# A change to a kernel

A Trainium2 kernel in raw Bass. Each change is traced through the code before it is run; then its result is given, and at the end why.

## The inputs

From the reference program:

~~~python
D_MODEL = 1024
BATCH = 1
SEQ = 256
DEPTH = 2
GRID_W = 64
CTX_LEN = 256
HEAD_DIM = 64
BLK = 128
WINDOW = 128
ROPE_THETA = 10000.0
EPS = 1e-6
NEG = -1e30
N_HEADS_A = 8
N_KV_A = 2
GROUP_A = N_HEADS_A // N_KV_A
N_HEADS_B = 8
N_KV_B = 2
GROUP_B = N_HEADS_B // N_KV_B
QA_W = N_HEADS_A * HEAD_DIM
KVA_W = N_KV_A * HEAD_DIM
QB_W = N_HEADS_B * HEAD_DIM
KVB_W = N_KV_B * HEAD_DIM
IN_AB = QA_W + 2 * KVA_W + QB_W + 2 * KVB_W
AB_SPLITS = (QA_W, QA_W + KVA_W, QA_W + 2 * KVA_W, QA_W + 2 * KVA_W + QB_W, QA_W + 2 * KVA_W + QB_W + KVB_W)
MIX_AB = QA_W + QB_W
N_HEADS_C = 8
DV_C = 2 * HEAD_DIM
IN_C = 3 * N_HEADS_C * DV_C
MIX_C = N_HEADS_C * DV_C
N_GROUPS = 4
EXPERTS_PER_GROUP = 8
N_EXPERTS = N_GROUPS * EXPERTS_PER_GROUP
TOP_K = 2
D_EXPERT = 512
N_EVEN = (DEPTH + 1) // 2
N_ODD = DEPTH // 2
NSA_HEADS = 8
NSA_KV_GROUPS = 2
NSA_HEAD_DIM = 64
NSA_BRANCHES = 3
CMP_BLOCK = 32
CMP_STRIDE = 16
CMP_HIDDEN = 256
SEL_BLOCK = 64
N_SELECT = 16
N_LOCAL = 2
MLA_HEADS = 8
def setup_inputs(seed=0):
    out = dict(first_inputs(seed))
    for name, value in second_inputs(seed + 1).items():
        if name != "x":
            out[name + "_2"] = value
    return out
def setup_inputs(seed=0):
    import zlib
    import numpy as np
    out = dict(_drawn_inputs(seed))
    spreads = {}
    factors = {'norm_mix': 3.235,
     'qn_a': 8.0,
     'kn_a': 8.0,
     'sink_a': 8.0,
     'qn_b': 8.0,
     'kn_b': 8.0,
     'qn_c': 6.568,
     'kn_c': 6.87,
     'lam_c': 2.722,
     'b_group': 5.61,
     'b_expert': 8.0,
     'cmp_pos_k_2': 7.8,
     'mla_q_norm_2': 8.0,
     'mla_kv_norm_2': 3.194,
     'nsa_out_norm_2': 4.353,
     'mla_out_norm_2': 4.192,
     'mlp_norm_2': 2.843}
    for name, (base, spread) in spreads.items():
        noise = np.random.default_rng([zlib.crc32(name.encode()), seed]).standard_normal(out[name].shape)
        drawn = base * np.exp(spread * noise) if base else spread * noise
        out[name] = __import__('jax').numpy.asarray(drawn.astype(out[name].dtype))
    for name, factor in factors.items():
        out[name] = (out[name] * factor).astype(out[name].dtype)
    return out
~~~

## The kernel

This version passes the check below. Parts that the changes do not touch are left out, as marked.

~~~python
from contextlib import ExitStack, contextmanager
import numpy as np
import concourse.bass as bass
from concourse import mybir
P = 128
D = 1024
KB = D // P
DEPTH = 2
SEQ = 256
CTX = 256
TOK = SEQ + CTX
HD = 64
# ... lines 13 to 20 left out
SCALE = HD ** -0.5
MLA_D = 96
MLA_SCALE = MLA_D ** -0.5
# ... lines 24 to 43 left out
EXPERT_LAPS = [(PAIRS - 1 - n) // 2 for n in LEAD_PAIRS]
# ... lines 45 to 63 left out
    at, out = 0, {}
    for name, width in spec:
# ... lines 66 to 68 left out
def constants():
    c = {}
    part = np.arange(P)
# ... lines 72 to 77 left out
    rows, cols = np.repeat(np.arange(4, dtype=np.float32), 64), np.tile(np.arange(64, dtype=np.float32), 4)
# ... lines 79 to 89 left out
    keep = np.concatenate([(end[None] <= q[t][:, None]) for t in range(2)], 1)
# ... lines 91 to 106 left out
        self.places, self.at, self.count, self.user = EARLY_PLACES, 0, 0, {}
    def resize(self, size):
        self.places, self.at = list(range(size)), 0
    def take(self):
        slot = self.places[self.at % len(self.places)]
        before = self.user.get(slot)
# ... lines 113 to 117 left out
    def __init__(self, sem, unit=1):
        self.sem, self.unit, self.n, self.laps = sem, unit, 0, []
# ... lines 120 to 127 left out
    def next(self, more=1):
        self.n += more
        return self.value()
# ... lines 131 to 142 left out
def build(nc, t):
# ... lines 144 to 148 left out
    with ctx:
        def sb(name, shape, dt=f32):
            return ctx.enter_context(nc.sbuf_tensor(name, shape, dt))
        def sem(name):
            return ctx.enter_context(nc.semaphore(name))
# ... lines 154 to 156 left out
        hT = sb("hT", [P, KB, TOK])
        hX = hT[:, 0:4, :].rearrange("p a (b n) -> p (a b) n", n=SEQ)
        gate = sb("gate", [P, 2, 2, D])
        rows = sb("rows", [P, 4, D])
        arena = sb("arena", [P, 18432])
        psum = ctx.enter_context(nc.psum_tensor("psum", [P, 8, 512], f32))
        def pa(name, at=0, width=None):
            o, w = par_at[name]
            return par[:, o + at:o + at + (width or w - at)]
        def co(name, at=0, width=None):
            o, w = con_at[name]
            return con[:, o + at:o + at + (width or w - at)]
# ... lines 169 to 187 left out
        sumsq = sb("sumsq", [P, 3, 8])
# ... lines 189 to 191 left out
        nbias, psums, esink, rden, mx = (sb(n, [P, 4, 8]) for n in ("nbias", "psums", "esink", "rden", "mx"))
# ... lines 193 to 198 left out
        probs = arena[:, 12288:14336].rearrange("p (b n) -> p b n", b=2)
        probsT = arena[:, 14336:16384].rearrange("p (b n) -> p b n", b=2)
# ... lines 201 to 207 left out
        oA = rows
# ... lines 209 to 251 left out
        PR = arena[:, 0:2 * IN2].rearrange("p (t n) -> p t n", t=2)
# ... lines 253 to 258 left out
        vBD = arena[:, 9152:9664].rearrange("p (h n) -> p h n", h=8)
# ... lines 260 to 272 left out
        gs = spare[:, 3392:3440].rearrange("p (t n) -> p t n", t=2)
# ... lines 274 to 280 left out
        G_ATTN, G_Q, G_KV, G_MIX, G_MLP = 0, 16, 20, 22, 38
# ... lines 282 to 299 left out
        params_in, consts_in, x_in, out_done = (sem(n) for n in ("params_in", "consts_in", "x_in", "out_done"))
        first_in = sem("first_in")
        zeroed = sem("zeroed")
        loaded = [sem(f"loaded{i}") for i in range(23)]
        used = sem("used")
        mm_v, v_free = sem("mm_v"), sem("v_free")
        mm_a, a_free = sem("mm_a"), sem("a_free")
        v_step, a_step, p_step = sem("v_step"), sem("a_step"), sem("p_step")
        c_ready, mod_row = sem("c_ready"), sem("mod_row")
        x_tile = sem("x_tile")
        x_ready, ss_ready, rs_done, xn_ready, gain_ready = (sem(n) for n in ("x_ready", "ss_ready", "rs_done", "xn_ready", "gain_ready"))
        hs_ready, hs_done, rows_ready = sem("hs_ready"), sem("hs_done"), sem("rows_ready")
        att_s, att_m, att_e, att_t, att_tv, att_ta, att_pv, att_o = (
            sem(n) for n in ("att_s", "att_m", "att_e", "att_t", "att_tv", "att_ta", "att_pv", "att_o"))
        ab_scored, ab_biased, ab_exp, ab_inverse, ab_spread, ab_copied, ab_turned, ab_tv, ab_ta, ab_pv, ab_out = (
            sem("ab_" + n) for n in ("scored", "biased", "exp", "inverse", "spread", "copied", "turned", "tv", "ta", "pv", "out"))
        c_scored, c_biased, c_exp, c_mixed, c_turned, c_ta, c_pv, c_out = (
            sem("c_" + n) for n in ("scored", "biased", "exp", "mixed", "turned", "ta", "pv", "out"))
# ... lines 318 to 323 stand in the diff
        x_fetched = [sem(f"x_fetched{b}") for b in range(2)]
        c_normed, c_squared, c_rooted, c_last = (sem("c_" + n) for n in ("normed", "squared", "rooted", "last"))
        value_product, value_sum, value_copied, value_made = (sem("value_" + n) for n in ("product", "sum", "copied", "made"))
        hrow_ready = sem("hrow_ready")
        x_half, route_ready, columns_stored, columns_in = sem("x_half"), sem("route_ready"), sem("columns_stored"), sem("columns_in")
        gate_columns, gate_turned, gate_taken, gate_stored = (
            sem("gate_" + n) for n in ("columns", "turned", "taken", "stored"))
        gate_in = [sem(f"gate_in{w}") for w in range(2)]
        kv_turned = sem("kv_turned")
        half_in, half_ready, half_used, relu_done, sums_ready = (sem(n) for n in ("half_in", "half_ready", "half_used", "relu_done", "sums_ready"))
        o_turned, o_taken, mix_ready, mix_done = (sem(n) for n in ("o_turned", "o_taken", "mix_ready", "mix_done"))
        rounds_ready = sem("rounds_ready")
        late = [{n: sem(f"late_{n}{l}") for n in ("loaded", "free", "product", "v", "a", "step", "round", "added")} for l in range(2)]
# ... lines 337 to 346 left out
        def steps_ab():
            out = []
            for tile in (2, 3, 0, 1):
                nk = 512 if tile >= 2 else 256
                wide = 512 // nk
                for kind in range(2):
                    for j in range(4 // wide):
                        out.append(dict(tile=tile, nk=nk, wide=wide, kind=kind, pair=j * wide, kv=2 * kind + j * wide // 2,
                                        first=j == 0, last=j == 4 // wide - 1, unit=len(out), head=2 * j * wide))
# ... lines 356 to 361 left out
        AB_WIDE = sum(g["nk"] == 512 for g in AB_STEPS)
        ADDS = [[(2, 0), (3, 0), (2, 1), (3, 1), (0, 0), (1, 0), (0, 1), (1, 1)], [(0, 0), (1, 0), (0, 1), (1, 1)]]
        C_STEPS = [(tile, h) for tile in range(2) for h in range(8)]
        def groups_2():
            out = []
            for m in (0, 1):
                nk = P * (m + 1)
                def half(x, h):
                    return x[64 * (h % 2):64 * (h % 2) + 64]
                q = [half(qT2, h)[:, h // 2, P * m:P * m + P] for h in range(8)]
# ... lines 372 to 378 stand in the diff
                        hs = list(range(h0, h0 + 1024 // nk))[:8]
                        g = dict(nk=nk, heads=hs, mask=(P * m, co("causal")), sink=None, dv=HD)
                        if kind != "mla":
# ... lines 382 to 395 stand in the diff
              dict(norm=[(0, 2, 1), (4, 4, 2)], v=(128, 128, 0), q=(256, 2, 4), k=(0, 0)),
              dict(norm=[(0, 4, 2), (4, 2, 3)], v=(384, 128, 128), q=(0, 2, 6), k=(256, 2))]
        def turn_bank(l, j):
            return 4 if j == 3 else 2 * ((11 * l + 9 + j // 2) % 2) + j % 2
        def score_at(g, u):
            half = len(g["heads"]) // 2
            return 512 * (u // half) + g["nk"] * (u % half) if g.get("parted") else g["nk"] * u
        def width(g):
            return g["nk"] * len(g["heads"])
# ... lines 405 to 408 left out
        def _(pool):
# ... lines 410 to 415 left out
            ss, hs, step = Tally(ss_ready), Tally(hs_ready), Tally(p_step)
# ... lines 417 to 421 left out
            def rsqrt_rows(nt):
                pool.wait_ge(ss_ready, ss.next())
                rsqrt(rstd[:, 0, 0:nt], sumsq[:, 0, 0:nt], D).then_inc(rs_done, 1)
            def rsqrt_half(r):
                pool.wait_ge(ss_ready, ss.next())
                rsqrt(rstd[:, 0, 2 * r:2 * r + 2], sumsq[:, 0, 2 * r:2 * r + 2], D).then_inc(rs_done, 1)
            def rsqrt_heads(jobs, n, width=8):
                for j in range(jobs):
                    pool.wait_ge(hs_ready, hs.next())
                    b = 1 + (hs.n - 1) % 2
                    rsqrt(rstd[:, b, 0:width], sumsq[:, b, 0:width], n).then_inc(hs_done, 1)
# ... lines 433 to 436 left out
            def mixes(l):
                for m in range(2):
                    pool.wait_ge(mix_ready, 2 * l + m + 1)
# ... lines 440 to 445 stand in the diff
                pool.wait_ge(c_out, 4 * q + 4)
                squares = blank[:, 0:512].rearrange("p (h n) -> p h n", h=4)
# ... lines 448 to 492 left out
            rsqrt_heads(2 * 2 + 2 * 4, HD)
# ... lines 494 to 498 left out
            for l in range(DEPTH):
                rsqrt_rows(2)
# ... lines 501 to 506 stand in the diff
                pool.wait_ge(ss_ready, ss.next())
                rsqrt(rstd[:, 0, m:m + 1], sumsq[:, 0, m:m + 1], D).then_inc(rs_done, 1)
        @block.scalar
        def _(act):
# ... lines 511 to 518 left out
            def so_far(sem):
                return own.setdefault(sem.name, Tally(sem)).next()
# ... lines 521 to 565 left out
            def norm(n, which, tiles):
                act.wait_ge(gain_ready, n + 1)
                for r in (1, 0)[2 - len(tiles) // 2:]:
                    cols = slice(SEQ * (len(tiles) // 2 - 1 - r), SEQ * (len(tiles) // 2 - r))
                    for k in (2, 6):
# ... lines 571 to 573 left out
                        for j in range(2):
                            inst = act.activation(dst[:, k + j, cols], bank[:, SEQ * j:SEQ * j + SEQ], ACT.Identity,
                                                  bias=modT[n // 2][:, 24 * which + k + j, r:r + 1], scale=gain[:, which, k + j, r:r + 1])
                        inst.then_inc(a_free, 1)
                        act.wait_ge(a_free, so_far(a_free))
            def norm2(g):
                for m in range(2):
                    act.wait_ge(mm_a, jobs.next())
                    bank = next_bank()
                    for j in range(4):
                        inst = act.activation(hT[:, 4 + j, P * m:P * m + P], bank[:, P * j:P * j + P], ACT.Copy, scale=g2[:, g + 4 + j:g + 5 + j])
# ... lines 585 to 596 stand in the diff
                    act.wait_ge(mm_a, jobs.next())
                    bank = next_bank()
                    for b in range(3):
                        g = G_Q + 2 * l + b if b < 2 else G_KV + l
                        inst = act.activation(cqT[:, b, P * m:P * m + P], bank[:, P * b:P * b + P], ACT.Copy, scale=g2[:, g:g + 1])
                    inst.then_inc(a_free, 1)
                def query_T(m):
                    act.wait_ge(mm_a, jobs.next())
                    act.activation(qT2[:, :, P * m:P * m + P], next_bank().rearrange("p (h n) -> p h n", h=4), ACT.Copy).then_inc(a_free, 1)
                def up_T(dst, m):
                    for j in range(2):
                        act.wait_ge(mm_a, jobs.next())
                        bank = next_bank()
                        act.activation(dst[0:MLA_D, 4 * j:4 * j + 4, P * m:P * m + P],
                                       bank[0:MLA_D, :].rearrange("p (h n) -> p h n", h=4), ACT.Copy).then_inc(a_free, 1)
                def keys_T(which, m):
                    act.wait_ge(mm_a, jobs.next())
                    act.activation(kSD[:, which, :, P * m:P * m + P], next_bank()[:, 0:256].rearrange("p (g n) -> p g n", g=2), ACT.Copy).then_inc(a_free, 1)
# ... lines 615 to 666 left out
            def heads_c():
                for c in range(4):
                    for tile in range(4) if c >= 2 else (2, 3):
# ... lines 670 to 673 left out
                        if c < 2:
                            cols = slice(P * (tile - 2), P * (tile - 2) + P)
                            act.activation(qC[:, 4 * c:4 * c + 4, cols], bank, ACT.Copy).then_inc(a_free, 1)
                            act.wait_ge(a_free, so_far(a_free))
                        else:
                            act.activation(kT[:, 4 * c - 8:4 * c - 4, P * tile:P * tile + P], bank, ACT.Copy).then_inc(a_free, 1)
                            act.wait_ge(a_free, so_far(a_free))
            def values_c():
# ... lines 682 to 688 stand in the diff
                    s = psum[:, 2 * (b % 2):2 * (b % 2) + 2, :].rearrange("p a n -> p (a n)")
                    if g["sink"] is not None:
                        act.activation(esink[:, b, 0:heads], mx[:, b, 0:heads], ACT.Exp)
                    for u in range(heads):
                        at = score_at(g, u)
                        inst = act.activation(probs[:, b % 2, nk * u:nk * u + nk], s[:, at:at + nk], ACT.Exp,
                                              bias=nbias[:, b, u:u + 1], scale=g["scale"], accum_out=psums[:, b, u:u + 1])
# ... lines 696 to 701 stand in the diff
                        act.activation(probsT[:, (turned.n - 1) % 2, 512:1024], psum[:, 5, :], ACT.Copy).then_inc(att_ta, 1)
                        act.wait_ge(att_ta, so_far(att_ta))
# ... lines 704 to 711 stand in the diff
                    act.wait_ge(ab_biased, n + 1)
                    nk, heads = g["nk"], 2 * g["wide"]
                    s = flat(2 * (n % 2))
                    if not g["kind"]:
                        act.activation(esink[:, b, 0:heads], mx[:, b, 0:heads], ACT.Exp)
                    for u in range(heads):
                        inst = act.activation(probs_ab[b][:, nk * u:nk * u + nk], s[:, nk * u:nk * u + nk], ACT.Exp,
                                              bias=nbias[:, b, u:u + 1], accum_out=psums[:, b, u:u + 1])
                    inst.then_inc(ab_exp, 1)
                def evac(n):
                    if AB_STEPS[n]["nk"] == 512:
                        act.wait_ge(ab_turned, n + 1)
                        act.activation(probsT[:, n % 2, 512:1024], psum[:, 5, :], ACT.Copy).then_inc(ab_ta, 1)
# ... lines 725 to 741 left out
            def attention_c():
                def exps(n):
                    b = n % 4
                    act.wait_ge(c_biased, n + 1)
                    for u in range(2):
                        inst = act.activation(probs_c[b][:, 512 * u:512 * u + 512], psum[:, 2 * (n % 2) + u, :], ACT.Exp,
                                              bias=nbias[:, b, u:u + 1], accum_out=psums[:, b, u:u + 1])
                    inst.then_inc(c_exp, 1)
# ... lines 750 to 768 left out
            def outputs_T(nt, gains=None):
                for k in range(1, KB, 2):
                    act.wait_ge(mm_a, jobs.next())
                    bank = next_bank()
                    scale = 1.0 if gains is None else gains[:, 0:1]
# ... lines 774 to 906 left out
            chunks.n += 4
            moe(1)
# ... lines 909 to 915 stand in the diff
                mlp()
                chunks.n += 32
            final_squares()
        @block.vector
        def _(dve):
            jobs, chunks = Tally(mm_v), Tally(used)
            heads_done, norms_done = Tally(hs_done), Tally(rs_done)
            scored, expd, turned, valued = Tally(att_s), Tally(att_e), Tally(att_t), Tally(att_pv)
# ... lines 924 to 926 left out
            def so_far(sem):
                return own.setdefault(sem.name, Tally(sem)).next()
# ... lines 929 to 943 left out
                dve.tensor_scalar(nsink[:, :], pa("sink"), -1.0, None, ALU.mult)
# ... lines 945 to 1050 left out
            def heads_ab():
                for j in range(12):
# ... lines 1053 to 1063 left out
                    keep = None
                    if b["v"]:
                        s0, w, d0 = b["v"]
                        keep = (vA[:, tile, d0:d0 + w], s0)
# ... lines 1068 to 1135 left out
            def attention(l, groups):
                def maxima(g):
                    dve.wait_ge(att_s, scored.next())
                    b, nk, heads = (scored.n - 1) % 4, g["nk"], len(g["heads"])
# ... lines 1140 to 1146 left out
                    if g["mask"]:
                        at, m = g["mask"]
                        w = m.shape[-1]
                        if g.get("parted"):
                            part = s[:, :, :, at:at + w]
                            m = m[:, None, None, :].to_broadcast([P, 2, heads // 2, w])
                        else:
                            part = s[:, :, at:at + w]
                            m = m[:, None, :].to_broadcast([P, heads, w])
                        dve.tensor_tensor(part, part, m, ALU.add).then_inc(v_step, 1)
# ... lines 1157 to 1159 left out
                    if g["sink"] is None:
                        dve.tensor_scalar(nbias[:, b, 0:heads], mx[:, b, 0:heads], -g["scale"], None, ALU.mult).then_inc(att_m, 1)
                        dve.wait_ge(att_m, so_far(att_m))
                    else:
                        h = g["sink"]
                        dve.scalar_tensor_tensor(nbias[:, b, 0:heads], mx[:, b, 0:heads], -g["scale"], nsink[:, h:h + heads], ALU.mult, ALU.min).then_inc(v_step, 1)
# ... lines 1166 to 1168 left out
                def evac(g):
                    dve.wait_ge(att_t, turned.next())
# ... lines 1171 to 1223 stand in the diff
                    dve.wait_ge(ab_scored, n + 1)
                    nk, heads = g["nk"], 2 * g["wide"]
                    s = flat(2 * (n % 2)).rearrange("p (u n) -> p u n", u=heads)
                    if g["kind"]:
                        dve.tensor_reduce(nbias[:, b, 0:heads], s, AX, ALU.max, negate=True).then_inc(ab_biased, 1)
                        return
                    if g["tile"] >= 2:
                        at = P if g["tile"] == 2 else 0
                        part = s[:, :, CTX + at:CTX + at + P]
                        m = co("window", at=SEQ * (g["tile"] - 2) + at, width=P)
                        dve.tensor_tensor(part, part, m[:, None, :].to_broadcast([P, heads, P]), ALU.add).then_inc(v_step, 1)
                        dve.wait_ge(v_step, so_far(v_step))
                    dve.tensor_reduce(mx[:, b, 0:heads], s, AX, ALU.max, negate=True).then_inc(v_step, 1)
                    dve.wait_ge(v_step, so_far(v_step))
                    sink = nsink[:, g["head"]:g["head"] + heads].rearrange("p (t s) -> p s t", s=2)
                    top, bias = (x[:, b, 0:heads].rearrange("p (s t) -> p s t", s=2) for x in (mx, nbias))
                    dve.tensor_tensor(bias, top, sink, ALU.min).then_inc(v_step, 1)
                    dve.wait_ge(v_step, so_far(v_step))
                    dve.tensor_tensor(top, bias, sink, ALU.subtract).then_inc(ab_biased, 1)
                def inverse(n):
# ... lines 1244 to 1246 left out
                    den = psums[:, b, 0:heads]
# ... lines 1248 to 1259 left out
                def finish(g):
                    dve.wait_ge(ab_copied, g["unit"] + 1)
                    dve.wait_ge(ab_pv, g["unit"] + 1)
                    cols = slice(P * g["tile"], P * g["tile"] + P)
                    dve.tensor_tensor(hT[:, 4 * g["kind"]:4 * g["kind"] + 4, cols], psum[:, 6, :].rearrange("p (k n) -> p k n", k=4),
                                      inv_rows.rearrange("p (k n) -> p k n", k=4), ALU.mult).then_inc(ab_out, 1)
# ... lines 1266 to 1278 left out
            def attention_c():
                def maxima(n):
                    dve.wait_ge(c_scored, n + 1)
                    s = flat(2 * (n % 2)).rearrange("p (u n) -> p u n", u=2)
                    dve.tensor_reduce(nbias[:, n % 4, 0:2], s, AX, ALU.max, negate=True).then_inc(c_biased, 1)
# ... lines 1284 to 1293 left out
                last = len(C_STEPS)
# ... lines 1295 to 1517 left out
            def moe(l):
# ... lines 1519 to 1653 left out
                add_pair(ADDS[l], last=True)
                dve.memset(mark[:, 0:1], 0.0).then_inc(x_ready, 1)
                dve.wait_ge(x_ready, so_far(x_ready))
            def scaled_T(dst, bank, g):
                return dve.tensor_tensor(dst, bank.rearrange("p (k n) -> p k n", k=4), g2[:, g:g + 4, None].to_broadcast([P, 4, P]), ALU.mult)
            def row_T(m, g):
                dve.wait_ge(mm_v, jobs.next())
                scaled_T(hT[:, 0:4, P * m:P * m + P], next_bank(), g).then_inc(v_free, 1)
# ... lines 1662 to 1668 stand in the diff
                dve.wait_ge(mix_done, 2 * l + 2)
                for h in range(2):
# ... lines 1671 to 1695 left out
            def project2(l):
# ... lines 1697 to 1717 left out
                def latent(m):
                    kept(m, LATENT)
                    q, kv, kr = (PR[:, m, at:at + n] for at, n in ((CQ2, 256), (CKV2, P), (KR2, 32)))
# ... lines 1721 to 1735 left out
                def query_up(m):
# ... lines 1737 to 1743 left out
                    part = q.rearrange("p (h n) -> p h n", h=8)[:, :, HD:MLA_D]
# ... lines 1745 to 1753 left out
                def kv_up(m):
                    k = k_rows[m].rearrange("p (h n) -> p h n", h=8)
                    for j in range(2):
                        kv = taken(m and j, 1).rearrange("p (h n) -> p h n", h=4)
# ... lines 1758 to 1794 left out
            def compress():
# ... lines 1796 to 1804 left out
                dve.wait_ge(v_free, so_far(v_free))
                dve.wait_ge(mm_v, jobs.next())
# ... lines 1807 to 1814 stand in the diff
                    inst.then_inc(v_step, 1)
                    dve.wait_ge(v_step, so_far(v_step))
# ... lines 1817 to 1940 left out
        def _(pe):
# ... lines 1942 to 1946 left out
            expd, tv, ta = Tally(att_e), Tally(att_tv), Tally(att_ta)
# ... lines 1948 to 2038 left out
            def raw_T(m, c):
# ... lines 2040 to 2043 left out
                def turn():
                    pe.wait_ge(*((x_tile, 9 + m) if c else (x_half, m + 1)))
                    pe.wait_ge(free, need)
                    for k in range(4):
                        inst = transpose(bank[:, P * k:P * k + P], X[:, 2 + m, 512 * c + P * k:512 * c + P * k + P])
                    inst.then_inc(mm_v if c else mm_a, 1)
                return turn
            def columns512(w, m, last, tokens=hT, meanwhile=None):
                turn = raw_T(*meanwhile) if meanwhile else None
# ... lines 2053 to 2061 left out
            def value_products():
# ... lines 2063 to 2071 left out
                def first(p, banks):
# ... lines 2073 to 2099 left out
            def heads(blocks, tiles_of, turn, modulate=False, context_behind=None, behind=None):
# ... lines 2101 to 2126 left out
                if behind:
                    first, rest = behind()
# ... lines 2129 to 2161 left out
                    inst = transpose(bank[:, P * j:P * j + P], R[b][:, P * j:P * j + P])
                inst.then_inc(mm_a, 1)
# ... lines 2164 to 2174 stand in the diff
                    if h:
                        pe.wait_ge(o_taken, 4 * l + 4)
                    for m in range(2):
                        for c in range(2):
                            pe.wait_ge(v_free, v_done.value(back=3))
                            bank = v_bank()
                            for i in range(4):
                                inst = pe.matmul(bank, hT[:, 4 * h + i, P * m:P * m + P], w[c][:, i, :], start=i == 0, stop=i == 3)
                            inst.then_inc(used if m else mm_v, 1)
# ... lines 2184 to 2189 stand in the diff
                pe.wait_ge(a_free, a_done.value())
                base = att_n[0]
                att_n[0] += len(groups)
                def scores(n):
                    g = groups[n]
                    if base + n >= 2:
                        pe.wait_ge(att_e, base + n - 1)
                    s = psum[:, 2 * ((base + n) % 2):2 * ((base + n) % 2) + 2, :].rearrange("p a n -> p (a n)")
                    order = range(len(g["scores"]))
                    if g.get("parted"):
                        order = [u for pair in zip(order[:len(order) // 2], order[len(order) // 2:]) for u in pair]
                    for u in order:
                        q, k = g["scores"][u]
                        at = score_at(g, u)
# ... lines 2204 to 2210 stand in the diff
                    p = probs[:, (base + n) % 2, :]
                    for b in range(width(groups[n]) // P):
                        inst = transpose(psum[:, 4 + b // 4, P * (b % 4):P * (b % 4) + P], p[:, P * b:P * b + P])
                    inst.then_inc(att_t, 1)
                def values(n):
# ... lines 2216 to 2243 stand in the diff
                pe.wait_ge(a_free, a_done.value())
                def half(x, s):
                    return x[64 * s:64 * s + 64]
                def scores(n):
                    g = AB_STEPS[n]
                    nk, cols = g["nk"], slice(P * g["tile"], P * g["tile"] + P)
                    if n >= 2:
                        pe.wait_ge(ab_exp, n - 1)
                    for t in range(g["wide"]):
                        for s in range(2):
                            inst = pe.matmul(psum[:, 2 * (n % 2) + s, nk * t:nk * t + nk], half(qT, s)[:, 4 * g["kind"] + g["pair"] + t, cols],
                                             half(kD, s)[:, g["kv"], 0:nk], start=True, stop=True)
                    inst.then_inc(ab_scored, 1)
# ... lines 2257 to 2269 left out
                def turn(n):
                    pe.wait_ge(ab_exp, n + 1)
                    if n:
                        evacuated(n)
                    p = probs_ab[n % 4]
                    for b in range(8):
                        inst = transpose(psum[:, 4 + b // 4, P * (b % 4):P * (b % 4) + P], p[:, P * b:P * b + P])
                    inst.then_inc(ab_turned, 1)
                def values(n):
# ... lines 2279 to 2283 left out
                    pT = probsT[:, n % 2, :].rearrange("p (s t b n) -> p s t b n", s=2, t=wide, b=blocks)
# ... lines 2285 to 2302 left out
            def attention_c():
                pe.wait_ge(value_made, 7)
                pe.wait_ge(a_free, a_done.value())
                def scores(n):
                    tile, h = C_STEPS[n]
                    if n >= 2:
                        pe.wait_ge(c_exp, n - 1)
                    for s in range(2):
                        x = slice(64 * s, 64 * s + 64)
                        inst = pe.matmul(psum[:, 2 * (n % 2) + s, :], qC[x, h, P * tile:P * tile + P], kT[x, h, :], start=True, stop=True)
                    inst.then_inc(c_scored, 1)
                def turn(n):
                    pe.wait_ge(c_mixed, n + 1)
                    if n >= 2:
                        pe.wait_ge(c_ta, n - 1)
                    for b in range(4):
                        inst = transpose(psum[:, 4 + n % 2, P * b:P * b + P], probs_c[n % 4][:, P * b:P * b + P])
                    inst.then_inc(c_turned, 1)
# ... lines 2321 to 2340 left out
            def output(tiles):
# ... lines 2342 to 2429 left out
            def moe(l):
# ... lines 2431 to 2439 left out
                if l:
# ... lines 2441 to 2444 left out
                    def part(m, c):
# ... lines 2446 to 2584 left out
            def turn(parts):
                pe.wait_ge(rows_ready, rws.next())
                for part in parts:
                    pe.wait_ge(a_free, a_done.value(back=3))
                    bank = a_bank()
                    for j, x in enumerate(part):
                        inst = transpose(bank[0:x.shape[-1], P * j:P * j + P], x)
                    inst.then_inc(mm_a, 1)
# ... lines 2593 to 2691 left out
            def mlp(l):
# ... lines 2693 to 2714 left out
                for c in range(8):
                    lower, upper = (x.rearrange("p (k n) -> p k n", k=2) for x in weights(2))
                    for j in range(2):
# ... lines 2718 to 2730 left out
                        if i < 15:
# ... lines 2732 to 2737 left out
                            p4 = product("p4", a22, t4, 4)
# ... lines 2739 to 2791 left out
        def _(sp):
# ... lines 2793 to 2812 left out
            def experts(l):
                def part(pair, j):
# ... lines 2815 to 2976 left out
    heads = np.concatenate([g[n][0] for n in ("qn_a", "kn_a", "qn_b", "kn_b", "qn_c", "kn_c")])
# ... lines 2978 to 3010 left out
~~~

## The check

Each version is built for the chip and then run in the instruction-level simulator with its race detector on. The run must end, and the outputs must be finite and agree with the reference within bounds. A version can fail by a data race, a semaphore race, a deadlock, NaN or inf, wrong values, a read of memory that it has not written, or a refusal by the build. The simulator fills memory that was never written with NaN and refuses most reads of bytes that still belong to an earlier tile.

## Change 1, to the kernel above

~~~diff
--- before.py
+++ after.py
@@ -318,6 +318,7 @@
         routed, exp_ready, chosen, pick_ready, sil_ready = (
             sem(n) for n in ("routed", "exp_ready", "chosen", "pick_ready", "sil_ready"))
         final_in, c_in = sem("final_in"), sem("c_in")
+        att_w, att_p, nsa_summed, nsa_squared, mix_sums = (sem(n) for n in ("att_w", "att_p", "nsa_summed", "nsa_squared", "mix_sums"))
         blanked, x_zeroed, x_placed, x_scattered, x_turned = (sem(n) for n in ("blanked", "x_zeroed", "x_placed", "x_scattered", "x_turned"))
         h_stored, table_in, slots_ready = sem("h_stored"), sem("table_in"), sem("slots_ready")
         first_gathered, second_ready = sem("first_gathered"), sem("second_ready")
@@ -372,7 +373,7 @@
                 parted = [0, 2, 4, 6, 1, 3, 5, 7]
                 out.append(dict(nk=16, heads=parted, mask=(0, co("cmp_add", at=16 * m, width=16)), sink=None, dv=HD, scale=SCALE,
                                 scores=[(q[h], half(kC, h)[:, h // 4, :]) for h in parted], pv_all=vBD, parted=True,
-                                gate=(m, 0), keep=co("cmp_keep", at=16 * m, width=1), out=oA[:, m, 0:512], first=True))
+                                gate=(m, 0), keep=co("cmp_keep", at=16 * m, width=1), kv=None))
                 for kind in ("sel", "win", "mla"):
                     w = 0 if kind == "sel" else 1
                     for h0 in range(0, 8, 1024 // nk):
@@ -382,14 +383,14 @@
                             hs = hs[0::2] + hs[1::2]
                             g.update(heads=hs, parted=True)
                         if kind == "mla":
-                            g.update(scale=MLA_SCALE, out=oA[:, m, 512 + HD * h0:512 + HD * (hs[-1] + 1)],
+                            g.update(scale=MLA_SCALE, at=HD * h0, out=oA[:, m, 512 + HD * h0:512 + HD * (hs[-1] + 1)],
                                      scores=[(qM[0:MLA_D, h, P * m:P * m + P], kM[0:MLA_D, h, 0:nk]) for h in hs],
                                      pv=[[VM[:, b, HD * h:HD * h + HD] for b in range(m + 1)] for h in hs])
                         else:
                             v0 = VW2 if w else VS2
-                            g.update(scale=SCALE, out=oA[:, m, HD * h0:HD * (h0 + len(hs))], gate=(m, 1 + w), first=False,
+                            g.update(scale=SCALE, gate=(m, 1 + w), kv=sorted({h // 4 for h in hs}),
                                      scores=[(q[h], half(kSD, h)[:, w, h // 4, 0:nk]) for h in hs],
-                                     pv=[[PR[:, b, v0 + HD * (h // 4):v0 + HD * (h // 4) + HD] for b in range(m + 1)] for h in hs])
+                                     v=[[PR[:, b, v0 + HD * kv:v0 + HD * kv + HD] for b in range(m + 1)] for kv in range(2)])
                         out.append(g)
             return out
         AB = [dict(norm=[(0, 8, 0)], v=None, q=(0, 4, 0), k=None),
@@ -440,6 +441,13 @@
                     rsqrt(rstd[:, 1 + m, 0:2], sumsq[:, 1 + m, 0:2], 512).then_inc(mix_done, 1)
             def latents():
                 rsqrt_heads(2, 256, 2)
+            def weighted(l):
+                weighed = [(n, g) for n, g in enumerate(groups_2()) if "gate" in g]
+                for i, (n, g) in enumerate(weighed):
+                    pool.wait_ge(att_w, len(weighed) * l + i + 1)
+                    b, heads, nk = (11 * l + n) % 4, len(g["heads"]), g["nk"]
+                    p = probs[:, b % 2, 0:heads * nk].rearrange("p (u n) -> p u n", u=heads)
+                    pool.tensor_tensor(p, p, rden[:, b, 0:heads, None].to_broadcast([P, heads, nk]), ALU.mult).then_inc(att_p, 1)
             def norm_four(q):
                 o = oA[:, q // 2, 512 * (q % 2):512 * (q % 2) + 512]
                 heads = o.rearrange("p (h n) -> p h n", h=4)
@@ -501,6 +509,7 @@
                 if not l:
                     pads2()
                 latents()
+                weighted(l)
                 mixes(l)
                 rsqrt_rows(2)
             for m in range(2):
@@ -585,12 +594,15 @@
                     inst.then_inc(a_free, 1)
                 squares([2, 3])
                 own[a_free.name].n += 2
+            def nsa_squares(l, m):
+                act.wait_ge(nsa_summed, 2 * l + m + 1)
+                act.activation(rows[:, m, 0:512], psum[:, 6, :], ACT.Square).then_inc(nsa_squared, 1)
             def mix_squares(l):
+                act.wait_ge(mix_sums, l + 1)
+                act.activation(sumsq[:, 1:3, 0], psum[:, 5, 0:2], ACT.Copy)
                 for m in range(2):
-                    for h in range(2):
-                        act.wait_ge(att_o, 11 * l + (4, 4, 9, 11)[2 * m + h])
-                        inst = act.activation(arena[:, 16384 + 1024 * m + 512 * h:16896 + 1024 * m + 512 * h], oA[:, m, 512 * h:512 * h + 512], ACT.Square, accum_out=sumsq[:, 1 + m, h:h + 1])
-                    inst.then_inc(mix_ready, 1)
+                    act.wait_ge(att_o, 3 * l + (1, 3)[m])
+                    act.activation(arena[:, 16384 + 1024 * m:16896 + 1024 * m], oA[:, m, 512:1024], ACT.Square, accum_out=sumsq[:, 1 + m, 1:2]).then_inc(mix_ready, 1)
             def project2(l):
                 act.wait_ge(zeroed, 2)
                 def latent_T(m):
@@ -682,7 +694,7 @@
                 for p in range(2):
                     act.wait_ge(value_product, 7 * p + 1)
                     act.activation(value_m1[p], psum[:, VALUE_BANKS[p][0], :], ACT.Copy).then_inc(value_copied, 1)
-            def attention(groups):
+            def attention(l, groups):
                 def exps(g):
                     act.wait_ge(att_m, exps_in.next())
                     b, nk, heads = (exps_in.n - 1) % 4, g["nk"], len(g["heads"])
@@ -696,6 +708,7 @@
                     inst.then_inc(att_e, 1)
                     act.wait_ge(att_e, so_far(att_e))
                 exps(groups[0])
+                exps(groups[1])
                 for n in range(len(groups)):
                     act.wait_ge(att_t, turned.next())
                     if width(groups[n]) == 1024:
@@ -704,8 +717,10 @@
                     else:
                         act.activation(mark[:, 1:2], par[:, 0:1], ACT.Copy).then_inc(att_ta, 1)
                         act.wait_ge(att_ta, so_far(att_ta))
-                    if n + 1 < len(groups):
-                        exps(groups[n + 1])
+                    if n + 2 < len(groups):
+                        exps(groups[n + 2])
+                    if n in (3, 9):
+                        nsa_squares(l, n // 9)
             def attention_ab():
                 def exps(n):
                     g, b = AB_STEPS[n], n % 4
@@ -909,7 +924,7 @@
             for l in range(DEPTH):
                 norm2(G_ATTN + KB * l)
                 project2(l)
-                attention(groups_2())
+                attention(l, groups_2())
                 mix_squares(l)
                 chunks.n += 4
                 norm2(G_MLP + KB * l)
@@ -1171,53 +1186,53 @@
                     w = min(512, width(g))
                     dve.tensor_copy(probsT[:, (turned.n - 1) % 2, 0:w], psum[:, 4, 0:w]).then_inc(att_tv, 1)
                     dve.wait_ge(att_tv, so_far(att_tv))
-                def output(g):
-                    dve.wait_ge(att_pv, valued.next())
-                    dve.wait_ge(att_e, expd.next())
-                    b, heads, dv = (valued.n - 1) % 4, len(g["heads"]), g["dv"]
-                    den = psums[:, b, 0:heads]
-                    if g["sink"] is not None:
-                        dve.tensor_tensor(den, den, esink[:, b, 0:heads], ALU.add).then_inc(v_step, 1)
-                        dve.wait_ge(v_step, so_far(v_step))
-                    dve.reciprocal(rden[:, b, 0:heads], den).then_inc(v_step, 1)
+                def weigh(n):
+                    g = groups[n]
+                    b, heads = (11 * l + n) % 4, len(g["heads"])
+                    dve.wait_ge(att_e, 11 * l + n + 1)
+                    r = rden[:, b, 0:heads]
+                    dve.reciprocal(r, psums[:, b, 0:heads]).then_inc(v_step, 1)
                     dve.wait_ge(v_step, so_far(v_step))
-                    o = psum[:, 6 + b % 2, 0:heads * dv].rearrange("p (u n) -> p u n", u=heads)
-                    r = rden[:, b, 0:heads]
                     if "keep" in g:
                         dve.tensor_scalar(r, r, g["keep"], None, ALU.mult).then_inc(v_step, 1)
                         dve.wait_ge(v_step, so_far(v_step))
-                    if "gate" in g:
-                        m, branch = g["gate"]
-                        h = g["heads"][0]
-                        chosen_gates = gs[:, m, 3 * h:3 * (h + heads)].rearrange("p (t s b) -> p s t b", s=2, b=3)[:, :, :, branch]
-                        dve.tensor_tensor(r.rearrange("p (s t) -> p s t", s=2), r.rearrange("p (s t) -> p s t", s=2), chosen_gates, ALU.mult).then_inc(v_step, 1)
-                        dve.wait_ge(v_step, so_far(v_step))
-                    if "gate" in g and not g["first"]:
-                        part = rows[:, 3, 0:heads * dv].rearrange("p (u n) -> p u n", u=heads)
-                        dve.tensor_tensor(part, o, r[:, :, None].to_broadcast([P, heads, dv]), ALU.mult).then_inc(v_step, 1)
-                        dve.wait_ge(v_step, so_far(v_step))
-                        out = g["out"].rearrange("p (t s n) -> p s t n", s=2, n=dv)
-                        dve.tensor_tensor(out, out, rows[:, 3, 0:heads * dv].rearrange("p (s t n) -> p s t n", s=2, n=dv), ALU.add).then_inc(att_o, 1)
-                        dve.wait_ge(att_o, so_far(att_o))
-                    elif g.get("parted"):
-                        dve.tensor_tensor(g["out"].rearrange("p (t s n) -> p s t n", s=2, n=dv), o.rearrange("p (s t) n -> p s t n", s=2),
-                                     rden[:, b, 0:heads].rearrange("p (s t) -> p s t", s=2)[:, :, :, None].to_broadcast([P, 2, heads // 2, dv]), ALU.mult).then_inc(att_o, 1)
-                        dve.wait_ge(att_o, so_far(att_o))
-                    else:
-                        dve.tensor_tensor(g["out"].rearrange("p (u n) -> p u n", u=heads), o,
-                                     rden[:, b, 0:heads, None].to_broadcast([P, heads, dv]), ALU.mult).then_inc(att_o, 1)
-                        dve.wait_ge(att_o, so_far(att_o))
+                    m, branch = g["gate"]
+                    h = min(g["heads"])
+                    chosen_gates = gs[:, m, 3 * h:3 * (h + heads)].rearrange("p (t s b) -> p s t b", s=2, b=3)[:, :, :, branch]
+                    dve.tensor_tensor(r.rearrange("p (s t) -> p s t", s=2), r.rearrange("p (s t) -> p s t", s=2), chosen_gates, ALU.mult).then_inc(att_w, 1)
+                    dve.wait_ge(att_w, so_far(att_w))
+                def output(n):
+                    g = groups[n]
+                    dve.wait_ge(att_pv, valued.next())
+                    dve.wait_ge(att_e, 11 * l + n + 1)
+                    b, heads = (11 * l + n) % 4, len(g["heads"])
+                    dve.reciprocal(rden[:, b, 0:heads], psums[:, b, 0:heads]).then_inc(v_step, 1)
+                    dve.wait_ge(v_step, so_far(v_step))
+                    o = psum[:, 7, g["at"]:g["at"] + HD * heads].rearrange("p (u n) -> p u n", u=heads)
+                    dve.tensor_tensor(g["out"].rearrange("p (u n) -> p u n", u=heads), o,
+                                 rden[:, b, 0:heads, None].to_broadcast([P, heads, HD]), ALU.mult).then_inc(att_o, 1)
+                    dve.wait_ge(att_o, so_far(att_o))
+                def summed_T(m):
+                    dve.wait_ge(nsa_summed, 2 * l + m + 1)
+                    scaled_T(hT[:, 0:4, P * m:P * m + P], psum[:, 6, :], G_MIX + KB * l).then_inc(o_taken, 1)
+                def finish(n):
+                    if "gate" not in groups[n]:
+                        output(n)
+                    elif n in (2, 8):
+                        summed_T(n // 8)
                 maxima(groups[0])
+                maxima(groups[1])
                 for n in range(len(groups)):
-                    if n + 1 < len(groups):
-                        maxima(groups[n + 1])
+                    if "gate" in groups[n]:
+                        weigh(n)
+                    if n + 2 < len(groups):
+                        maxima(groups[n + 2])
                     evac(groups[n])
                     if n + 1 == len(groups):
-                        for j in range(3):
-                            output_T(l, j)
+                        output_T(l, 1)
                     if n:
-                        output(groups[n - 1])
-                output(groups[-1])
+                        finish(n - 1)
+                finish(len(groups) - 1)
             def attention_ab():
                 def maxima(n):
                     g, b = AB_STEPS[n], n % 4
@@ -1662,7 +1677,7 @@
                 dve.wait_ge(v_free, so_far(v_free))
             def output_T(l, j):
                 m, h = j // 2, j % 2
-                dve.wait_ge(o_turned, 4 * l + j + 1)
+                dve.wait_ge(o_turned, 2 * l + m + 1)
                 scaled_T(hT[:, 4 * h:4 * h + 4, P * m:P * m + P], psum[:, turn_bank(l, j), :], G_MIX + KB * l + 4 * h).then_inc(o_taken, 1)
             def mixed_output(l):
                 output_T(l, 3)
@@ -1807,8 +1822,8 @@
                 bank = next_bank()
                 kc = bank[:, 0:30].rearrange("p (g i) -> p g i", g=2)
                 dve.tensor_copy(kC[:, :, 0:15], kc)
-                dve.tensor_tensor(vBD, bank[:, None, 64:128].to_broadcast([P, 8, HD]),
-                                  co("block_diag")[:, :, None].to_broadcast([P, 8, HD]), ALU.mult).then_inc(v_free, 1)
+                dve.tensor_tensor(vBD.rearrange("p (t s) n -> p s t n", s=2), bank[:, None, None, 64:128].to_broadcast([P, 2, 4, HD]),
+                                  co("block_diag").rearrange("p (s t) -> p s t", s=2)[:, :, :, None].to_broadcast([P, 2, 4, HD]), ALU.mult).then_inc(v_free, 1)
                 dve.wait_ge(v_free, so_far(v_free))
             def mlp(l):
                 def step(inst):
@@ -2164,11 +2179,16 @@
             att_n = [0]
             def output_T(l, j):
                 m, h = j // 2, j % 2
-                pe.wait_ge(att_o, 11 * l + (4, 4, 9, 11)[j])
+                pe.wait_ge(att_o, 3 * l + (1, 3)[m])
                 for i in range(4):
                     inst = transpose(psum[:, turn_bank(l, j), P * i:P * i + P], oA[:, m, P * (4 * h + i):P * (4 * h + i) + P])
                 inst.then_inc(o_turned, 1)
             def mixed_output(l):
+                pe.wait_ge(nsa_squared, 2 * l + 2)
+                for m in range(2):
+                    for i in range(4):
+                        inst = pe.matmul(psum[:, 5, m:m + 1], rows[:, m, P * i:P * i + P], co("ones", width=1), start=i == 0, stop=i == 3)
+                inst.then_inc(mix_sums, 1)
                 pe.wait_ge(o_taken, 4 * l + 3)
                 for h in range(2):
                     w = [x.rearrange("p (k n) -> p k n", k=4) for x in weights(2)]
@@ -2184,6 +2204,7 @@
                             if (h, m, c) == (0, 0, 0):
                                 output_T(l, 3)
                             if h and m:
+                                pe.wait_ge(mix_ready, 2 * l + 2)
                                 row_T(c)
             def attention(l, groups):
                 pe.wait_ge(v_free, v_done.value())
@@ -2204,7 +2225,10 @@
                         inst = pe.matmul(s[:, at:at + g["nk"]], q, k, start=True, stop=True)
                     inst.then_inc(att_s, 1)
                 def turn(n):
-                    pe.wait_ge(att_e, base + n + 1)
+                    if "gate" in groups[n]:
+                        pe.wait_ge(att_p, 8 * l + sum("gate" in g for g in groups[:n]) + 1)
+                    else:
+                        pe.wait_ge(att_e, base + n + 1)
                     if base + n:
                         pe.wait_ge(att_tv, base + n)
                         pe.wait_ge(att_ta, base + n)
@@ -2216,28 +2240,45 @@
                     g = groups[n]
                     pe.wait_ge(att_tv, base + n + 1)
                     pe.wait_ge(att_ta, base + n + 1)
-                    if base + n >= 2:
-                        pe.wait_ge(att_o, base + n - 1)
-                    pT, dv, b = probsT[:, (base + n) % 2, :], g["dv"], 0
-                    o = psum[:, 6 + (base + n) % 2, :]
-                    if "pv_all" in g:
-                        inst = pe.matmul(o, pT[:, 0:P], g["pv_all"].rearrange("p h n -> p (h n)"), start=True, stop=True)
-                    for u, vs in enumerate(g.get("pv", [])):
-                        for m, vb in enumerate(vs):
-                            inst = pe.matmul(o[:, dv * u:dv * u + dv], pT[:, P * b:P * b + P], vb, start=m == 0, stop=m == len(vs) - 1)
-                            b += 1
-                    inst.then_inc(att_pv, 1)
+                    pT = probsT[:, (base + n) % 2, :]
+                    if "gate" not in g:
+                        if n > 8:
+                            pe.wait_ge(att_o, 3 * l + 1)
+                        o, b = psum[:, 7, g["at"]:], 0
+                        for u, vs in enumerate(g["pv"]):
+                            for m, vb in enumerate(vs):
+                                inst = pe.matmul(o[:, HD * u:HD * u + HD], pT[:, P * b:P * b + P], vb, start=m == 0, stop=m == len(vs) - 1)
+                                b += 1
+                        inst.then_inc(att_pv, 1)
+                        return
+                    o = psum[:, 6, :]
+                    if g["kv"] is None:
+                        if n:
+                            pe.wait_ge(o_taken, 4 * l + 1)
+                            pe.wait_ge(nsa_squared, 2 * l + 1)
+                        v = g["pv_all"].rearrange("p h n -> p (h n)")
+                        for t in range(4):
+                            pe.matmul(o[:, P * t:P * t + P], v[:, P * t:P * t + P], pT[:, 0:P], start=t == 0, stop=False)
+                        return
+                    nb, last = g["nk"] // P, n in (2, 8)
+                    p4 = pT.rearrange("p (s t b n) -> p s t b n", s=2, b=nb, n=P)
+                    for i, kv in enumerate(g["kv"]):
+                        for b in range(nb):
+                            for s in range(2):
+                                inst = pe.matmul(o[64 * s:64 * s + 64, 256 * kv:256 * kv + 256], g["v"][kv][b], p4[:, s, 2 * i:2 * i + 2, b, :],
+                                                 start=False, stop=last and b == nb - 1 and kv == 1)
+                    if last:
+                        inst.then_inc(nsa_summed, 1)
                 scores(0)
+                scores(1)
                 for n in range(len(groups)):
-                    if n + 1 < len(groups):
-                        scores(n + 1)
+                    if n + 2 < len(groups):
+                        scores(n + 2)
+                    if n + 1 == len(groups):
+                        output_T(l, 1)
+                    turn(n)
                     if n:
                         values(n - 1)
-                    if n + 1 == len(groups):
-                        output_T(l, 0)
-                        output_T(l, 1)
-                    turn(n)
-                output_T(l, 2)
                 values(len(groups) - 1)
             def attention_ab():
                 pe.wait_ge(v_free, v_done.value())
~~~

### Trace

1. Hunks in order.
- H1: new semaphores `att_w`, `att_p`, `nsa_summed`, `nsa_squared`, `mix_sums`.
- H2, H3: gated groups lose `out`/`first`, gain `kv`, `v`; mla gains `at`.
- H4, H5: Pool `weighted(l)` scales `probs[:, b % 2]` by `rden`; waits `att_w`, increments `att_p`.
- H6: ScalarE `nsa_squares` (bank 6 to `rows[:, m, 0:512]`); `mix_squares` copies `psum[:, 5, 0:2]` to `sumsq[:, 1:3, 0]`.
- H7 to H10: ScalarE `attention(l, groups)`; `exps` runs two groups ahead; `nsa_squares` at n = 3, 9.
- H11: VectorE `weigh`, `output` (bank 7), `summed_T` (bank 6 to `hT[:, 0:4]`); `maxima` two ahead.
- H12: `o_turned` wait becomes `2 * l + m + 1`.
- H13: `vBD` written in permuted head order.
- H14, H15: TensorE `att_o` counts, ones-matmuls into bank 5, `mix_ready` wait before `row_T`.
- H16, H17: `turn` waits `att_p`; `values` rewritten; `scores` two ahead; `turn(n)` before `values(n - 1)`.

2. Groups per layer. m = 0 (nk 128, one h0): 0 cmp, 1 sel, 2 win, 3 mla. m = 1 (nk 256, h0 = 0, 4): 4 cmp, 5 and 6 sel, 7 and 8 win, 9 and 10 mla. Total 11; gated 0, 1, 2, 4 to 8, which is 8 and matches `8 * l`. Three mla groups match `3 * l`. Widths: cmp 128, all others 1024.

3. Engine orders at l = 0.
- TensorE: scores0, scores1, scores2, turn0, scores3, turn1, values0, scores4, turn2, values1.
- ScalarE: exps0, exps1, ta0, exps2, ta1, exps3.
- VectorE: max0, max1, weigh0, max2, evac0, weigh1, max3, evac1.

4. Does the deeper lookahead deadlock? scores2 waits `att_e >= 1` (exps0, after max0). turn0 waits `att_p >= 1`: Pool waits `att_w >= 1`, given by weigh0 after `att_e >= 1`. max2 waits `att_s >= 3`, given before turn0. scores3 waits `att_e >= 2`. exps2 follows ta0, which waits `att_t >= 1`. scores4 waits `att_e >= 3`, exps2, which needs only turn0 and max2. No cycle in these trips.

At n = 3, ScalarE `nsa_squares(0, 0)` waits `nsa_summed >= 1`, incremented in values2, which TensorE issues after turn3 in iteration 3; values2 needs `att_ta >= 3`, already given. exps5 precedes it and needs max5, which needs scores5, issued before turn3 and waiting on exps3. That resolves. values4 (iteration 5) waits `o_taken >= 1` and `nsa_squared >= 1`; `summed_T(0)` is finish(2) in VectorE iteration 3. Met. At n = 9, values8 comes after turn9; turn9 waits `att_e >= 10`, exps9 in ScalarE iteration 7. Met.

5. `probs[:, b % 2]`, written by `exps(n + 2)`, read by turn(n) and Pool. exps(n+2) follows `act.wait_ge(att_t, turned.next())` for n, so turn(n) has completed, and turn(n) followed `att_p` for gated n. exps0 and exps1 use separate slots. Pool's read of `probs` follows `att_w`, which follows `dve.wait_ge(att_e, 11 * l + n + 1)`. For l = 1, b = 11 % 4 = 3 agrees with `(base + n) % 2 = 1`. Operands are SBUF only, legal for Pool.

6. Score banks `2 * ((base + n) % 2)`: scores(n+2) waits `att_e >= base + n + 1`, exps(n), which followed max(n) through `att_m`. Both readers are done.

7. Four-slot statistics. `psums[b]` of mla group 3 is read by output(3) in VectorE iteration 4; the next writer is exps7, waiting on max7 in VectorE iteration 5, after output(3) ended with its `att_o` self-wait. `rden[b]`: Pool reads slot n; weigh(n+4) waits exps(n+4), after ta(n+2), after turn(n+2), long after `att_p` for n. `nbias` of max(n+4) follows scores(n+4), which waited exps(n+2). Closed by those chains.

8. `probsT[:, n % 2]`, written by evac(n) and ta(n), read by values(n). The reorder moved values(n-1) after turn(n). The writer evac(n+2) waits `att_t` from turn(n+2); values(n) is issued in iteration n+1, before turn(n+2). The Trainium skill, "TensorE: Matmul & The Clock Gate", states that matmuls start and end in program order, so the completion of turn(n+2) covers values(n).

9. Bank 7, new home of mla outputs. values3 writes 0:512, read by output(3). values9 waits `att_o >= 1` and writes columns 0:256 (`at` = 0). values10 has `n > 8`, and also waits only `att_o >= 3 * l + 1`, writing columns 256:512. Is values10 kept apart from output(9), which reads `psum[:, 7, 0:256]`? values10 waits `att_tv >= 11`: evac10 in VectorE iteration 10. VectorE then runs `output_T(l, 1)` and finish(9), that is output(9), which waits `att_pv >= 2` from values9. TensorE after values9 goes to values10 with waits `att_tv >= 11`, `att_ta >= 11`, `att_o >= 1`. output(9) gives `att_o = 2`, which values10 does not wait for. Conversely output(9) does not wait for `att_pv = 3`. Neither orders the other. The Trainium skill, "PSUM — Partial Sum Buffer", states that a TensorE write and a VectorE read in one bank and quadrant collide even at disjoint columns. Both cover 128 partitions of bank 7. This is an unordered bank conflict in both layers.

10. Bank 6 readers. `nsa_summed` releases both VectorE `summed_T(m)` and ScalarE `nsa_squares(l, m)`, each reading all of `psum[:, 6, :]`. summed_T(0) follows evac3 and max5; nsa_squares follows ta3 and exps5. exps5 waits on max5, which precedes summed_T(0), so it gives no order against it. No wait links the two: ScalarE does not wait `o_taken`, VectorE does not wait `nsa_squared`. The same page counts a ScalarE read against a VectorE read in one bank and quadrant as a collision. This pair occurs at n = 3 of layer 0, before step 9.

11. Bank 6 accumulation. The cmp group sets `start` only at t = 0, which clears the bank's bits on all four quadrants; t = 1 to 3 overwrite and set their columns; sel and win then add with `start=False`. The output `o[64 * s:64 * s + 64]` starts at 0 or 64, a column tile. Layout: column block t holds heads 2t and 2t+1; `p4[:, s, 2 * i:2 * i + 2, b, :]` gives 256 columns for blocks 2kv, 2kv+1. `vBD` (t s) order maps parted slot (s t) to head 2t+s. `min(g["heads"])` equals h0. Values look consistent.

12. Tail counts. `o_turned` now has two increments a layer (j = 1, 3), matching `2 * l + m + 1`. `o_taken` has four: summed_T twice, output_T(1), output_T(3). Bank 5: the ones-matmuls wait `nsa_squared >= 2` and follow values10, which waited `att_ta >= 11`. Group m = 1's `start` clears bits after group 0 finished; data stays. `turn_bank(0, 1) = 3`, used by scores9, whose exps9 precedes turn9. `turn_bank(l, 3) = 4`, apart from the ScalarE read of bank 5. The writer of `co("ones")` and the bodies of `v_bank` and TensorE `row_T` are left out.

13. Weighing. No deadlock, illegal operand or wrong layout was found. Two bank conflicts follow from printed lines: read against read on bank 6 (first in time) and values10's write against output(9)'s read on bank 7, where the wait stops at `3 * l + 1`. Both are unordered on every schedule. The forecast is a data race on a PSUM bank; a pass would need the detector to track addresses only.

Verdict before the run: it fails with a data race (chance of passing: 24 in 100).

### Result

The version failed with a data race.

~~~text
PsumBankConflict: PSUM bank conflict (core 0): Activation READ(psum) and the earlier DVE READ(psum) both use PSUM bank 6, partitions 0-31, and nothing orders them: the earlier instruction is DVE instruction #1308 and engine Activation is only synchronized with DVE instructions through #1306.
Prior Instruction I-4685 : DVE TensorTensor wait:S[nsa_summed]>=1 out=[dt.float32@hT_set:[[4096, 128], [512, 4], [1, 128]]] in=[dt.float32@psum_set+3072:[[4096, 128], [1, 512]], dt.float32@g2_set+22:[[56, 128], [1, 4], [0, 128]]] op=AluOpType.mult  update:S[o_taken]++1
Current Instruction I-1523 : ACT Activation wait:S[nsa_summed]>=1 out=[dt.float32@rows_set:[[4096, 128], [1, 512]]] in=[dt.float32@psum_set+3072:[[4096, 128], [1, 512]], 0, 1, 0] func=ActivationFunctionType.Square  update:S[nsa_squared]++1
~~~

## Trying a fix

Step 10: DVE #1308 (I-4685, `summed_T`) and Activation I-1523 (`nsa_squares`) both read bank 6 after `nsa_summed` >= 1; Activation knows DVE only through #1306. `summed_T` must wait for `nsa_squared`. Step 9's slip is the same: values10 must wait for output(9), `3 * l + 2`.

~~~diff
--- before.py
+++ after.py
@@ -1215,4 +1215,5 @@
                 def summed_T(m):
                     dve.wait_ge(nsa_summed, 2 * l + m + 1)
+                    dve.wait_ge(nsa_squared, 2 * l + m + 1)
                     scaled_T(hT[:, 0:4, P * m:P * m + P], psum[:, 6, :], G_MIX + KB * l).then_inc(o_taken, 1)
                 def finish(n):
@@ -2244,5 +2245,5 @@
                     if "gate" not in g:
                         if n > 8:
-                            pe.wait_ge(att_o, 3 * l + 1)
+                            pe.wait_ge(att_o, 3 * l + n - 8)
                         o, b = psum[:, 7, g["at"]:], 0
                         for u, vs in enumerate(g["pv"]):
~~~

ScalarE now finishes with bank 6 before VectorE reads it, and output(9) finishes before values10 writes bank 7. Neither wait closes a cycle: `nsa_squares` needs only exps5, whose maxima(5) precedes `summed_T(0)`, and output(9) needs values9 and an evacuation already released by turn10. The remaining risk is a hidden conflict over `rows`, `hT` or bank 5 in left-out lines, or a numeric slip in the new layout. Chance of passing: 77 in 100.

The patched version passed the check.

The run confirms both waits together; neither was tested alone, and the patched version was not run on a chip. It cures the fault by ordering the two pairs that the bank rule keeps apart: the square with `summed_T`, and values10 with output(9). The second wait also holds values10 behind VectorE's `output_T(l, 1)` and the reciprocal of output(9), which do not touch bank 7. "`summed_T` must wait for `nsa_squared`" is too strong: the bank rule asks only that one of the two readers wait for the other, in either order. "`nsa_squares` needs only exps5" is false: it also waits for `nsa_summed`, and at m = 1 it follows the evacuation of group 9, with no exps after it.

## Why change 1 failed

The rule comes from the Trainium skill, "PSUM — Partial Sum Buffer": two engines on one bank and quadrant collide, a read against a read included. A shared wait on the producer orders neither reader.

Before the change the shown attention code read banks 6 and 7 from VectorE alone. TensorE wrote them alternately, and a group's values waited for the output two groups earlier, the last reader of that bank.

A chip would be harmed whenever the two reads overlap: that page reports status 1004 and wrong data for colliding readers. This kernel on a chip: not run.

The trace in hindsight. Step 10 decided it, with "No wait links the two", and step 13 ranked it first in time. The result settles the closing doubt: the detector orders by bank and quadrant, and counts read against read.

Step 9's second fault is not reached by the message, and no run tested it alone. The patched version closes it with `3 * l + n - 8`, which is `3 * l + 2` for group 10.

Step 12 rested on left-out lines for `co("ones")`, `v_bank` and `row_T`. Step 4 ran only l = 0; the passing run covers both layers.

To carry over. When a change lets two engines access one PSUM bank and quadrant, check that a chain of waits puts one access after the other's completion. This holds for two reads, and for a matmul write at other columns than a read.
